# A change to a kernel

A Trainium2 kernel in Tile for eight cores. Each change is traced through the code before it is run; then its result is given, and at the end why.

## The inputs

From the reference program:

~~~python
D_MODEL = 1024
BATCH = 1
SEQ = 2048
DEPTH = 1
N_MIXERS = 4
EXPAND = 2
EXP_WIDTH = EXPAND * D_MODEL
CHUNK = 128
GM_HEADS = 8
GM_HEAD_DIM = EXP_WIDTH // GM_HEADS
CONV_WIDTH = 31
SHORT_CONV_WIDTH = 3
POOL_WINDOWS = (2, 4, 8, 16)
POOL_GROUP = EXP_WIDTH // len(POOL_WINDOWS)
EPS = 1e-6
N_GM = (DEPTH + 3) // N_MIXERS
N_CV = (DEPTH + 2) // N_MIXERS
N_SC = (DEPTH + 1) // N_MIXERS
N_PL = DEPTH // N_MIXERS
kernel_name = "hybrid_interleaved_conv_pool_gmlp_encoder"
_first_inputs = setup_float32
_narrow_inputs = setup_float32
~~~

The reference program's inputs, by name, type and shape, before any split over the cores:

~~~text
x: bfloat16 [1, 2048, 1024]
c: bfloat16 [1, 1024]
norm_g: bfloat16 [1, 1024]
ada_w: bfloat16 [1, 1024, 3072]
ada_b: bfloat16 [1, 3072]
gm_w_in: bfloat16 [1, 1024, 6144]
gm_ln_g: bfloat16 [1, 2048]
gm_ln_b: bfloat16 [1, 2048]
gm_sp_w: bfloat16 [1, 8, 128, 128]
gm_sp_b: bfloat16 [1, 8, 128]
gm_w_out: bfloat16 [1, 2048, 1024]
cv_w_in: bfloat16 [0, 1024, 6144]
cv_dw_w: bfloat16 [0, 31, 2048]
cv_dw_b: bfloat16 [0, 2048]
cv_ln_g: bfloat16 [0, 2048]
cv_ln_b: bfloat16 [0, 2048]
cv_w_out: bfloat16 [0, 2048, 1024]
sc_w_in: bfloat16 [0, 1024, 8192]
sc_conv_w: bfloat16 [0, 3, 2048]
sc_w_out: bfloat16 [0, 2048, 1024]
pl_w_in: bfloat16 [0, 1024, 4096]
pl_w: bfloat16 [0, 4, 512, 512]
pl_b: bfloat16 [0, 4, 512]
pl_scale: bfloat16 [0, 2048]
pl_w_out: bfloat16 [0, 2048, 1024]
final_g: bfloat16 [1024]
~~~

## The kernel

This version passes the check below.

~~~python
import concourse.bass as bass
from concourse import mybir
from concourse.libnrt import PhysicalAddress
from concourse.masks import make_identity
from concourse.replica_groups import get_dma_mask_from_physical, logical_to_physical_core_id
BF = mybir.dt.bfloat16
F32 = mybir.dt.float32
ACT = mybir.ActivationFunctionType
ALU = mybir.AluOpType
ENG = mybir.EngineType
ALL8 = ("core_a", "core_b", "hbm")
EPS = 1e-6
R = 32
G = 128 // R
N = 1024 // G
NP = 256 // R
def input_shard_spec():
    return {"x": (None, ALL8, None)}
def kernel(tc, ins, outs):
    nc = tc.nc
    out = outs[0]
    out2 = out[0] if len(out.shape) == 3 else out
    x = ins["x"][0]
    w_in = ins["gm_w_in"][0]
    w_out = ins["gm_w_out"][0]
    sp_w = ins["gm_sp_w"][0]
    ada_w = ins["ada_w"][0].rearrange("(k p) n -> p k n", p=128)
    ada_b = ins["ada_b"].rearrange("o (k p) -> (o k) p", p=128)
    def rows128(name):
        return ins[name].rearrange("o (k p) -> (o k) p", p=128)
    with (
        tc.sbuf_pool(name="cst", bufs=1) as cst,
        tc.sbuf_pool(name="wts", bufs=1) as wts,
        tc.sbuf_pool(name="act", bufs=1) as act,
        tc.sbuf_pool(name="tmp", bufs=3) as tmp,
        tc.psum_pool(name="ps", bufs=1) as ps,
        tc.manual_schedule(engines={ENG.PE, ENG.DVE, ENG.Activation, ENG.Pool, ENG.SP}),
    ):
        nc.scalar.preload_act_table(ACT.Silu)
        x_sb = [cst.tile([128, 1024], BF, name=f"x{t}", tag=f"x{t}") for t in range(2)]
        nc.sync.dma_start(out=x_sb[0][:], in_=x[0:128, :])
        nc.sync.dma_start(out=x_sb[1][:, 0:512], in_=x[128:256, 0:512])
        crow = cst.tile([8, 128], BF, name="crow")
        nc.sync.dma_start(out=crow[:], in_=rows128("c"))
        vec = cst.tile([42, 128], BF, name="vec")
        nc.sync.dma_start(out=vec[0:8, :], in_=rows128("norm_g"))
        nc.gpsimd.dma_start(out=vec[10:26, :], in_=rows128("gm_ln_g"))
        nc.gpsimd.dma_start(out=vec[26:42, :], in_=rows128("gm_ln_b"))
        pid_sp = nc.sync.partition_id()
        pid = nc.scalar.partition_id()
        ada_sb = [cst.tile([128, 4, 256], BF, name=f"ada{i}") for i in range(2)]
        for i in range(2):
            nc.scalar.dma_start(
                out=ada_sb[i][:], in_=ada_w[:, i * 4:(i + 1) * 4, bass.ds(pid * 256, 256)]
            )
        nc.scalar.dma_start(out=vec[8:10, :], in_=ada_b[bass.ds(pid * 2, 2), :])
        nc.scalar.dma_start(out=x_sb[1][:, 512:1024], in_=x[128:256, 512:1024])
        warm = cst.tile([128, 512], BF, name="warm")
        nc.vector.memset(warm[:], 0.0)
        mhalf = cst.tile([128, 2], F32, name="mhalf")
        nc.vector.memset(mhalf[:], -0.5)
        ones = cst.tile([128, 128], BF, name="ones")
        nc.vector.memset(ones[:], 1.0)
        epst = cst.tile([128, 1], F32, name="epst")
        nc.vector.memset(epst[:], EPS)
        ident = cst.tile([128, 128], BF, name="ident")
        make_identity(nc, ident[:])
        w4 = [wts.tile([128, 2, 512], BF, name=f"w4_{i}") for i in range(4)]
        w_sb = [
            None if j == 4 else wts.tile([128, 8, 512], BF, name=f"w{j}", tag=f"w{j}")
            for j in range(12)
        ]
        def w_src(j):
            return w_in[:, j * 512:(j + 1) * 512].rearrange("(k p) n -> p k n", p=128)
        spw_sb = cst.tile([64, 8, 256], BF, name="spw_sb", tag="spw")
        nc.sync.dma_start(
            out=spw_sb[:], in_=sp_w.rearrange("h (a two) q -> a h (two q)", two=2)
        )
        for i in range(1):
            nc.sync.dma_start(out=w4[i][:], in_=w_src(4)[:, 2 * i:2 * i + 2, :])
        mine = cst.tile([128, 2], F32, name="mine")
        every = cst.tile([128, 8, 2], F32, name="every")
        gmine = cst.tile([128, 1], F32, name="gmine")
        gevery = cst.tile([128, 8, 1], F32, name="gevery")
        rec = [cst.tile([128, 8, N], BF, name=f"rec{q}") for q in range(NP)]
        gv = [act.tile([128, 2048], BF, name=f"gv{t}") for t in range(2)]
        def warmup(n):
            for _ in range(n):
                d_ps = ps.tile([128, 512], F32, name="d_ps", tag="mm", bufs=4)
                nc.tensor.matmul(d_ps[:], lhsT=warm[:, 0:128], rhs=warm[:], start=True, stop=True)
        with tc.collective(
            replica_groups=[list(range(8))], shared_outs=[every[:], gevery[:]], sems=2,
        ) as cc:
            ss = cst.tile([128, 6], F32, name="ss")
            def square_act(t, lo, hi, col):
                nc.scalar.activation(
                    out=gv[0][:, t * 1024 + lo:t * 1024 + hi], in_=x_sb[t][:, lo:hi],
                    func=ACT.Square, scale=1.0 / 32, accum_out=ss[:, col:col + 1],
                )
            def square_dve(t, lo, hi, col):
                nc.vector.scalar_tensor_tensor(
                    gv[1][:, t * 1024 + lo:t * 1024 + hi], x_sb[t][:, lo:hi], 1.0 / 1024,
                    x_sb[t][:, lo:hi], op0=ALU.mult, op1=ALU.mult, accum_out=ss[:, col:col + 1],
                )
            rs = cst.tile([128, 2], F32, name="rs")
            dg = [cst.tile([128, 128], BF, name=f"dg{t}") for t in range(2)]
            square_act(0, 512, 1024, 0)
            square_dve(0, 0, 512, 1)
            square_dve(1, 0, 512, 2)
            nc.vector.scalar_tensor_tensor(
                rs[:, 0:1], ss[:, 0:1], EPS, ss[:, 1:2], op0=ALU.add, op1=ALU.add
            )
            nc.vector.tensor_scalar(ss[:, 5:6], ss[:, 2:3], EPS, None, op0=ALU.add)
            nc.gpsimd.tensor_tensor(rs[:, 0:1], rs[:, 0:1], mhalf[:, 0:1], op=ALU.pow)
            warmup(7)
            ct_ps = ps.tile([128, 8], BF, name="ct_ps", tag="mm", bufs=4)
            nc.tensor.transpose(ct_ps[:], crow[:], ident[0:8, 0:8])
            cact = cst.tile([128, 8], BF, name="cact")
            nc.scalar.activation(out=cact[:], in_=ct_ps[:], func=ACT.Silu)
            nc.scalar.preload_act_table(ACT.Gelu_apprx_tanh)
            warmup(3)
            vt_ps = ps.tile([128, 10], BF, name="vt_ps", tag="mm", bufs=4)
            nc.tensor.transpose(vt_ps[:], vec[0:10, :], ident[0:10, 0:10])
            cols = cst.tile([128, 10], F32, name="cols")
            nc.vector.tensor_copy(out=cols[:], in_=vt_ps[:])
            mod_ps = ps.tile([128, 2], F32, name="mod_ps", tag="mm", bufs=4)
            for k in range(8):
                for j in range(2):
                    go = nc.tensor.matmul(
                        mod_ps[:, j:j + 1],
                        lhsT=ada_sb[k // 4][:, k % 4, j * 128:(j + 1) * 128],
                        rhs=cact[:, k:k + 1], start=(k == 0 and j == 0), stop=(k == 7),
                        skip_group_check=True,
                    )
            nc.vector.tensor_scalar(dg[0][:], ident[:], rs[:, 0:1], None, op0=ALU.mult)
            nc.vector.tensor_tensor(mine[:], mod_ps[:], cols[:, 8:10], op=ALU.add)
            inc = cc.remote_dma_broadcast_einops(
                every[:], mine[:], remote_sem=cc.sems[0], repeat="R p f -> S p R f"
            )
            cc.wait_inc(cc.sems[0], inc, acquire=[every[:]])
            mod = every[:].rearrange("p r f -> p (r f)")
            square_act(1, 768, 1024, 3)
            square_dve(1, 512, 768, 4)
            nc.vector.scalar_tensor_tensor(
                rs[:, 1:2], ss[:, 4:5], ss[:, 5:6], ss[:, 3:4], op0=ALU.add, op1=ALU.add
            )
            nc.gpsimd.tensor_tensor(rs[:, 1:2], rs[:, 1:2], mhalf[:, 1:2], op=ALU.pow)
            nc.vector.tensor_scalar(dg[1][:], ident[:], rs[:, 1:2], None, op0=ALU.mult)
            xt = []
            for k2 in range(4):
                xt.append(ps.tile([128, 2, 256], F32, name="xt", tag=("sp", "acc")[k2 // 2], bufs=2))
            def normalise(t):
                for k in range(8):
                    nc.tensor.matmul(
                        xt[k % 2 + k // 4 * 2][:, k // 2 % 2, t * 128:(t + 1) * 128],
                        lhsT=x_sb[t][:, k * 128:(k + 1) * 128], rhs=dg[t][:], start=True, stop=True,
                    )
            normalise(0)
            spT = cst.tile([128, 8, 128], BF, name="spT")
            lcols = cst.tile([128, 42], F32, name="lcols")
            st_ps = ps.tile([128, 8, 128], BF, name="st_ps", tag="mm", bufs=4)
            for h in range(8):
                for b in range(2):
                    nc.tensor.transpose(
                        st_ps[:, h, b * 64:(b + 1) * 64],
                        spw_sb[:, h, b * 128:(b + 1) * 128], ident[0:64, 0:64],
                    )
            lt_ps = ps.tile([128, 42], BF, name="lt_ps", tag="mm", bufs=4)
            nc.tensor.transpose(lt_ps[:], vec[:], ident[0:42, 0:42])
            normalise(1)
            def gated(inst, after=None):
                tc.add_manual_dep(
                    inst.ins, (after or go).ins.name,
                    mybir.DependencyInfo(mybir.DependencyClass.Sync, mybir.DependencyReason.DATA),
                    reason="short messages go ahead of the bulk loads",
                )
            def load_w(j, half):
                ks = slice(half * 4, half * 4 + 4)
                gated(nc.sync.dma_start(out=w_sb[j][:, ks, :], in_=w_src(j)[:, ks, :]))
            for i in range(1, 4):
                gated(nc.sync.dma_start(out=w4[i][:], in_=w_src(4)[:, 2 * i:2 * i + 2, :]))
            load_w(5, 0)
            load_w(5, 1)
            load_w(6, 0)
            spb = cst.tile([128, 1024], BF, name="spb")
            gated(nc.sync.dma_start(
                out=spb[:], in_=ins["gm_sp_b"].rearrange("o h p -> (o h p)").partition_broadcast(128)))
            adag = cst.tile([128, 8, 128], BF, name="adag")
            gated(nc.sync.dma_start(out=adag[:], in_=ada_w[:, :, bass.ds(pid_sp * 128 + 2048, 128)]))
            grow = cst.tile([1, 128], BF, name="grow")
            gated(nc.sync.dma_start(out=grow[:], in_=ada_b[bass.ds(pid_sp + 16, 1), :]))
            load_w(6, 1)
            load_w(7, 0)
            load_w(7, 1)
            scl = cst.tile([128, 8], F32, name="scl")
            nc.vector.scalar_tensor_tensor(
                scl[:], mod[:, 8:16], 1.0, cols[:, 0:8], op0=ALU.add, op1=ALU.mult
            )
            hT = []
            for k in range(8):
                h = cst.tile([128, 256], BF, name=f"h{k}")
                src = xt[k % 2 + k // 4 * 2][:, k // 2 % 2, :]
                if k == 0:
                    for t in range(2):
                        sl = slice(t * 128, (t + 1) * 128)
                        nc.vector.tensor_scalar(
                            h[:, sl], src[:, sl], scl[:, k:k + 1], mod[:, k:k + 1],
                            op0=ALU.mult, op1=ALU.add,
                        )
                elif k % 2 == 0:
                    nc.vector.tensor_scalar(
                        h[:], src, scl[:, k:k + 1], mod[:, k:k + 1], op0=ALU.mult, op1=ALU.add
                    )
                else:
                    nc.scalar.activation(
                        out=h[:], in_=src, func=ACT.Identity, scale=scl[:, k:k + 1], bias=mod[:, k:k + 1]
                    )
                hT.append(h)
            nc.vector.tensor_copy(out=lcols[:], in_=lt_ps[:])
            nc.vector.tensor_copy(
                out=spT[:].rearrange("q h (a two) -> q h two a", two=2),
                in_=st_ps[:].rearrange("q h (two a) -> q h two a", two=2),
            )
            A = cst.tile([128, 16, 128], BF, name="A")
            def affine2():
                for b in range(2):
                    r_ps = ps.tile([128, 4, 128], F32, name="r_ps", tag="sp", bufs=2)
                    nc.tensor.matmul(
                        r_ps[:].rearrange("p h q -> p (h q)"), lhsT=ones[:],
                        rhs=spT[:, b * 4:(b + 1) * 4, :].rearrange("p h q -> p (h q)"),
                        start=True, stop=True,
                    )
                    for i in range(b * 8, b * 8 + 8):
                        nc.vector.scalar_tensor_tensor(
                            A[:, i, :], r_ps[:, i // 2 - b * 4, :], lcols[:, 26 + i:27 + i],
                            spb[:, (i // 2) * 128:(i // 2 + 1) * 128], op0=ALU.mult, op1=ALU.add,
                        )
            gm_done = []
            def gate_exchange():
                gm_ps = ps.tile([128, 1], F32, name="gm_ps", tag="acc", bufs=2)
                for k in range(8):
                    nc.tensor.matmul(
                        gm_ps[:], lhsT=adag[:, k, :], rhs=cact[:, k:k + 1],
                        start=(k == 0), stop=False,
                    )
                gm_done.append(nc.tensor.matmul(
                    gm_ps[:], lhsT=grow[:], rhs=ones[0:1, 0:1], start=False, stop=True
                ))
                nc.scalar.copy(out=gmine[:], in_=gm_ps[:])
                inc = cc.remote_dma_broadcast_einops(
                    gevery[:], gmine[:], remote_sem=cc.sems[1], repeat="R p f -> S p R f"
                )
                cc.wait_inc(cc.sems[1], inc, acquire=[gevery[:]])
            pm = cst.tile([128, 128], F32, name="pm")
            pmv = pm[:].rearrange("p (g r) -> p g r", r=R)
            idv = ident[:].rearrange("p (g r) -> p g r", r=R)
            psel = cst.tile([128, R], F32, name="psel")
            nc.gpsimd.tensor_copy(out=psel[:], in_=idv[:, 0, :])
            for g in range(1, G):
                nc.gpsimd.tensor_tensor(psel[:], psel[:], idv[:, g, :], op=ALU.add)
            for g in range(G):
                nc.gpsimd.tensor_copy(out=pmv[:, g, :], in_=psel[:])
            st = [act.tile([128, 4, 6], F32, name=f"st{t}") for t in range(2)]
            vhat = [act.tile([128, 2048], BF, name=f"vh{t}") for t in range(2)]
            rv = act.tile([128, 2], F32, name="rv")
            mv = [act.tile([128, 2], F32, name=f"mv{t}") for t in range(2)]
            for j in range(4):
                v_ps = [ps.tile([128, 512], F32, name="v_ps", tag="mm", bufs=4) for t in range(2)]
                for k in range(8):
                    for t in range(2):
                        nc.tensor.matmul(
                            v_ps[t][:], lhsT=hT[k][:, t * 128:(t + 1) * 128],
                            rhs=w4[k // 2][:, k % 2, :] if j == 0 else w_sb[4 + j][:, k, :],
                            start=(k == 0), stop=(k == 7),
                        )
                    if j == 2 and k == 1:
                        gate_exchange()
                        for jj in (0, 1, 2, 3, 8, 9, 10, 11):
                            gated(nc.sync.dma_start(out=w_sb[jj][:], in_=w_src(jj)), gm_done[0])
                for t in range(2):
                    sl = slice(j * 512, (j + 1) * 512)
                    nc.scalar.activation(out=gv[t][:, sl], in_=v_ps[t][:], func=ACT.Gelu_apprx_tanh)
                    nc.vector.bn_stats(out=st[t][:, j, :], in_=gv[t][:, sl])
                if j == 1:
                    affine2()
            for t in range(2):
                nc.vector.bn_aggr(out=mv[t][:], in_=st[t][:].rearrange("p a b -> p (a b)"))
                nc.vector.tensor_scalar(rv[:, t:t + 1], mv[t][:, 1:2], EPS, None, op0=ALU.add)
            nc.gpsimd.tensor_tensor(rv[:], rv[:], mhalf[:], op=ALU.pow)
            for t in range(2):
                nc.vector.tensor_scalar(
                    vhat[t][:], gv[t][:], mv[t][:, 0:1], rv[:, t:t + 1],
                    op0=ALU.subtract, op1=ALU.mult,
                )
        wo_sb = []
        for j in range(4):
            w = wts.tile([128, 4, 1024], BF, name=f"wo{j}", tag=f"w{4 + j}")
            gated(nc.sync.dma_start(
                out=w[:], in_=w_out[j * 512:(j + 1) * 512, :].rearrange("(k p) n -> p k n", p=128)
            ))
            wo_sb.append(w)
        fgq = cst.tile([128, N], BF, name="fgq")
        xqh = [
            cst.tile([128, NP // 2, N], BF, name="xq0", tag="x0"),
            cst.tile([128, NP // 2 - 1, N], BF, name="xq1"),
        ]
        for t in range(2):
            xr = x[t * 128:(t + 1) * 128, :].rearrange("(q r) (g n) -> g r q n", r=R, g=G)
            for g in range(G):
                pr = slice(g * R, (g + 1) * R)
                if t == 0:
                    gated(nc.sync.dma_start(
                        out=fgq[pr, :],
                        in_=ins["final_g"][g * N:(g + 1) * N].partition_broadcast(R)))
                gated(nc.sync.dma_start(
                    out=xqh[t][pr, :, :], in_=xr[g][:, 0:xqh[t].shape[1], :]))
        with tc.collective(
            replica_groups=[list(range(8))],
            shared_outs=[t[:] for t in rec], sems=NP,
        ) as cc:
            uT, uv = {}, {}
            def spatial(i):
                s_ps = ps.tile([128, 2, 128], F32, name="s_ps", tag="sp", bufs=2)
                for n in range(2):
                    nc.tensor.matmul(
                        s_ps[:, n, :], lhsT=vhat[n][:, i * 128:(i + 1) * 128],
                        rhs=spT[:, i // 2, :], start=True, stop=True,
                    )
                vs = tmp.tile([128, 2, 128], BF, name="vs")
                nc.vector.scalar_tensor_tensor(
                    vs[:], s_ps[:], lcols[:, 10 + i:11 + i],
                    A[:, i:i + 1, :].to_broadcast([128, 2, 128]), op0=ALU.mult, op1=ALU.add,
                )
                p = act.tile([128, 256], BF, name=f"uv{i}")
                nc.vector.tensor_tensor(
                    p[:], uT.pop(i)[:], vs[:].rearrange("p a b -> p (a b)"), op=ALU.mult
                )
                uv[i] = p
            def proj(i, w, func, dst):
                u_ps = ps.tile([128, 256], F32, name="u_ps", tag="mm", bufs=4)
                c0 = (i % 4) * 128
                for k in range(8):
                    nc.tensor.matmul(
                        u_ps[:], lhsT=w[:, k, c0:c0 + 128], rhs=hT[k][:],
                        start=(k == 0), stop=(k == 7),
                    )
                nc.scalar.activation(out=dst[:], in_=u_ps[:], func=func)
            diag = cst.tile([128, 8, 128], BF, name="diag", tag="spw")
            for k in range(8):
                nc.gpsimd.tensor_scalar(
                    diag[:, k, :], ident[:], gevery[:, k, :], None, op0=ALU.mult
                )
            LAG = 5
            for i in range(16):
                uT[i] = tmp.tile([128, 256], BF, name="uT", bufs=LAG + 2)
                proj(i, w_sb[i // 4], ACT.Gelu_apprx_tanh, uT[i])
                if i >= LAG:
                    spatial(i - LAG)
            gT = []
            for i in range(16):
                sz = tmp.tile([128, 256], BF, name="sz")
                proj(i, w_sb[8 + i // 4], ACT.Silu, sz)
                if i < LAG:
                    spatial(16 - LAG + i)
                g = uv[i]
                nc.vector.tensor_tensor(g[:], uv[i][:], sz[:], op=ALU.mult)
                gT.append(g)
                if i == 3:
                    gate = cst.tile([128, 1024], BF, name="gate")
                    dflat = diag[:].rearrange("p k q -> p (k q)")
                    for b in range(2):
                        sl = slice(b * 512, (b + 1) * 512)
                        g_ps = ps.tile([128, 512], F32, name="g_ps", tag="acc", bufs=2)
                        nc.tensor.matmul(
                            g_ps[:], lhsT=ones[:], rhs=dflat[:, sl], start=True, stop=True
                        )
                        nc.vector.tensor_copy(out=gate[:, sl], in_=g_ps[:])
                for c in {4: (0,), 5: (1,), 6: (2, 3), 7: (4,), 8: (5,), 9: (6, 7), 10: (8,),
                          11: (9,), 12: (10,), 13: (11, 12), 14: (13,), 15: (14, 15)}.get(i, ()):
                    w = wo_sb[c // 4][:, c % 4, :]
                    nc.vector.tensor_tensor(w, w, gate[:], op=ALU.mult)
            outv = out2.rearrange("(s q r) (g n) -> q g r s n", s=8, q=NP, g=G)
            nc.scalar.preload_act_table(ACT.Sqrt)
            state = {}
            LAST = NP - 1
            def total_of(q):
                sq = state[q][1]
                tot = ps.tile([128, 1], F32, name="tot", tag="sp", bufs=2)
                for g in range(G):
                    cs = slice(g * R, (g + 1) * R)
                    nc.tensor.matmul(
                        tot[cs, :], lhsT=pm[:, cs], rhs=sq[:], start=True, stop=True,
                        tile_position=(0, g * R),
                    )
                rms = tmp.tile([128, 1], F32, name="rms")
                nc.scalar.activation(
                    out=rms[:], in_=tot[:], func=ACT.Sqrt, scale=1.0 / 1024, bias=epst[:]
                )
                state[q] = (state[q][0], rms)
            def scale_out(q):
                r, rms = state[q]
                rp = tmp.tile([128, 1], F32, name="rp")
                nc.vector.reciprocal(rp[:], rms[:])
                nc.vector.tensor_scalar(rec[q][:, 0, :], r[:], rp[:], None, op0=ALU.mult)
            o_ps = {}
            def project(q, i):
                if q not in o_ps:
                    tag, bufs = (("acc", 2), ("acc", 2), ("mm", 4))[q % 3]
                    o_ps[q] = ps.tile([128, N], F32, name="o_ps", tag=tag, bufs=bufs)
                    if q == LAST:
                        rows = slice(q * R % 128, q * R % 128 + R)
                        for g in range(G):
                            nc.tensor.matmul(
                                o_ps[q][g * R:(g + 1) * R, :], lhsT=ident[:, rows],
                                rhs=x_sb[1][:, g * N:(g + 1) * N],
                                start=True, stop=False, tile_position=(0, g * R),
                            )
                for g in range(G):
                    nc.tensor.matmul(
                        o_ps[q][g * R:(g + 1) * R, :],
                        lhsT=gT[i][:, q * R:(q + 1) * R],
                        rhs=wo_sb[i // 4][:, i % 4, g * N:(g + 1) * N],
                        start=(i == 0 and q < LAST), stop=(i == 15), tile_position=(0, g * R),
                    )
            for q in range(2):
                for i in range(12):
                    project(q, i)
            for q in range(NP):
                for i in range(12 if q < 2 else 0, 16):
                    project(q, i)
                    if q == 2 and i == 7:
                        total_of(0)
                        scale_out(0)
                    if q > 1 and i == (13 if q == 2 else 9 if q < LAST else 8):
                        total_of(q - 1)
                        if q > 2:
                            scale_out(q - 1)
                if q < LAST:
                    r = tmp.tile([128, N], F32, name="r", bufs=2)
                    nc.vector.tensor_tensor(
                        r[:], o_ps[q][:], xqh[q * 2 // NP][:, q % (NP // 2), :], op=ALU.add
                    )
                else:
                    r = o_ps[q]
                if q == 2:
                    scale_out(q - 1)
                sq = tmp.tile([128, 1], F32, name="sq")
                junk2 = tmp.tile([128, N], BF, name="junk2", bufs=1)
                nc.scalar.activation(out=junk2[:], in_=r[:], func=ACT.Square, accum_out=sq[:])
                rf = tmp.tile([128, N], F32, name="rf", bufs=2)
                nc.vector.tensor_tensor(rf[:], r[:], fgq[:], op=ALU.mult)
                state[q] = (rf, sq)
            total_of(NP - 1)
            scale_out(NP - 1)
            for arm in tc.SwitchCoreId([ENG.Pool, ENG.SP], n=256):
                rank = arm.logical % 8
                if rank == 0:
                    cc.wait_entry_barrier(synchronizes=[rec[0][:]])
                    total = sum(
                        get_dma_mask_from_physical(
                            logical_to_physical_core_id(arm.logical + s, arm.node_id_4),
                            arm.pa.phys,
                        ).bit_count()
                        for s in range(1, 8)
                    )
                    for q in range(NP):
                        cc.wait_inc(cc.sems[q], total, acquire=[rec[q][:]])
                        for g in range(G):
                            nc.sync.dma_start(out=outv[q, g], in_=rec[q][g * R:(g + 1) * R, :, :])
                else:
                    tgt = logical_to_physical_core_id(arm.logical - rank, arm.node_id_4)
                    pa = PhysicalAddress.from_phys(tgt)
                    for q in range(NP):
                        cc.remote_dma(
                            rec[q][:, rank, :], rec[q][:, 0, :], remote_sem=cc.sems[q],
                            pid=pa.pnc, routing_id=pa.rid,
                            dma_engine_mask=get_dma_mask_from_physical(arm.pa.phys, tgt),
                        )
~~~

## The check

Each version is built for the chip and then run in the instruction-level simulator with its race detector on. The run must end, and the outputs must be finite and agree with the reference within bounds. A version can fail by a data race, a semaphore race, a deadlock, NaN or inf, wrong values, a read of memory that it has not written, or a refusal by the build. The simulator fills memory that was never written with NaN and refuses most reads of bytes that still belong to an earlier tile. Tile gives a tile its slot at its first write; tiles of one tag take their slots in the order in which the code first writes them, while other ready work may be reordered; a deadlock over slots is found when the kernel is built.

## Change 1, to the kernel above

~~~diff
--- before.py
+++ after.py
@@ -118,21 +118,25 @@
             cact = cst.tile([128, 8], BF, name="cact")
             nc.scalar.activation(out=cact[:], in_=ct_ps[:], func=ACT.Silu)
             nc.scalar.preload_act_table(ACT.Gelu_apprx_tanh)
-            warmup(3)
+            nc.vector.tensor_scalar(dg[0][:], ident[:], rs[:, 0:1], None, op0=ALU.mult)
+            warmup(2)
+            mod_ps = ps.tile([128, 2], F32, name="mod_ps", tag="mm", bufs=4)
+            def matvec(half):
+                for k in range(half * 4, half * 4 + 4):
+                    for j in range(2):
+                        last = nc.tensor.matmul(
+                            mod_ps[:, j:j + 1],
+                            lhsT=ada_sb[k // 4][:, k % 4, j * 128:(j + 1) * 128],
+                            rhs=cact[:, k:k + 1], start=(k == 0 and j == 0), stop=(k == 7),
+                            skip_group_check=True,
+                        )
+                return last
+            matvec(0)
             vt_ps = ps.tile([128, 10], BF, name="vt_ps", tag="mm", bufs=4)
-            nc.tensor.transpose(vt_ps[:], vec[0:10, :], ident[0:10, 0:10])
+            go1 = nc.tensor.transpose(vt_ps[:], vec[0:10, :], ident[0:10, 0:10])
             cols = cst.tile([128, 10], F32, name="cols")
             nc.vector.tensor_copy(out=cols[:], in_=vt_ps[:])
-            mod_ps = ps.tile([128, 2], F32, name="mod_ps", tag="mm", bufs=4)
-            for k in range(8):
-                for j in range(2):
-                    go = nc.tensor.matmul(
-                        mod_ps[:, j:j + 1],
-                        lhsT=ada_sb[k // 4][:, k % 4, j * 128:(j + 1) * 128],
-                        rhs=cact[:, k:k + 1], start=(k == 0 and j == 0), stop=(k == 7),
-                        skip_group_check=True,
-                    )
-            nc.vector.tensor_scalar(dg[0][:], ident[:], rs[:, 0:1], None, op0=ALU.mult)
+            go = matvec(1)
             nc.vector.tensor_tensor(mine[:], mod_ps[:], cols[:, 8:10], op=ALU.add)
             inc = cc.remote_dma_broadcast_einops(
                 every[:], mine[:], remote_sem=cc.sems[0], repeat="R p f -> S p R f"
@@ -145,14 +149,14 @@
                 rs[:, 1:2], ss[:, 4:5], ss[:, 5:6], ss[:, 3:4], op0=ALU.add, op1=ALU.add
             )
             nc.gpsimd.tensor_tensor(rs[:, 1:2], rs[:, 1:2], mhalf[:, 1:2], op=ALU.pow)
-            nc.vector.tensor_scalar(dg[1][:], ident[:], rs[:, 1:2], None, op0=ALU.mult)
-            xt = []
-            for k2 in range(4):
-                xt.append(ps.tile([128, 2, 256], F32, name="xt", tag=("sp", "acc")[k2 // 2], bufs=2))
+            xt = [
+                [ps.tile([128, 4, 128], F32, name="xt", tag=("sp", "acc")[t], bufs=2) for _ in range(2)]
+                for t in range(2)
+            ]
             def normalise(t):
                 for k in range(8):
                     nc.tensor.matmul(
-                        xt[k % 2 + k // 4 * 2][:, k // 2 % 2, t * 128:(t + 1) * 128],
+                        xt[t][k % 2][:, k // 2, :],
                         lhsT=x_sb[t][:, k * 128:(k + 1) * 128], rhs=dg[t][:], start=True, stop=True,
                     )
             normalise(0)
@@ -167,7 +171,6 @@
                     )
             lt_ps = ps.tile([128, 42], BF, name="lt_ps", tag="mm", bufs=4)
             nc.tensor.transpose(lt_ps[:], vec[:], ident[0:42, 0:42])
-            normalise(1)
             def gated(inst, after=None):
                 tc.add_manual_dep(
                     inst.ins, (after or go).ins.name,
@@ -178,7 +181,10 @@
                 ks = slice(half * 4, half * 4 + 4)
                 gated(nc.sync.dma_start(out=w_sb[j][:, ks, :], in_=w_src(j)[:, ks, :]))
             for i in range(1, 4):
-                gated(nc.sync.dma_start(out=w4[i][:], in_=w_src(4)[:, 2 * i:2 * i + 2, :]))
+                gated(
+                    nc.sync.dma_start(out=w4[i][:], in_=w_src(4)[:, 2 * i:2 * i + 2, :]),
+                    go1 if i == 1 else go,
+                )
             load_w(5, 0)
             load_w(5, 1)
             load_w(6, 0)
@@ -196,26 +202,34 @@
             nc.vector.scalar_tensor_tensor(
                 scl[:], mod[:, 8:16], 1.0, cols[:, 0:8], op0=ALU.add, op1=ALU.mult
             )
-            hT = []
-            for k in range(8):
-                h = cst.tile([128, 256], BF, name=f"h{k}")
-                src = xt[k % 2 + k // 4 * 2][:, k // 2 % 2, :]
-                if k == 0:
-                    for t in range(2):
-                        sl = slice(t * 128, (t + 1) * 128)
-                        nc.vector.tensor_scalar(
-                            h[:, sl], src[:, sl], scl[:, k:k + 1], mod[:, k:k + 1],
-                            op0=ALU.mult, op1=ALU.add,
-                        )
-                elif k % 2 == 0:
+            hT = [cst.tile([128, 256], BF, name=f"h{k}") for k in range(8)]
+            def modulate(t, k):
+                dst = hT[k][:, t * 128:(t + 1) * 128]
+                src = xt[t][k % 2][:, k // 2, :]
+                if k % 2 == 0:
                     nc.vector.tensor_scalar(
-                        h[:], src, scl[:, k:k + 1], mod[:, k:k + 1], op0=ALU.mult, op1=ALU.add
+                        dst, src, scl[:, k:k + 1], mod[:, k:k + 1], op0=ALU.mult, op1=ALU.add
                     )
                 else:
                     nc.scalar.activation(
-                        out=h[:], in_=src, func=ACT.Identity, scale=scl[:, k:k + 1], bias=mod[:, k:k + 1]
-                    )
-                hT.append(h)
+                        out=dst, in_=src, func=ACT.Identity, scale=scl[:, k:k + 1], bias=mod[:, k:k + 1]
+                    )
+            modulate(0, 0)
+            modulate(0, 1)
+            nc.vector.tensor_scalar(dg[1][:], ident[:], rs[:, 1:2], None, op0=ALU.mult)
+            v_first = [ps.tile([128, 512], F32, name="v_ps", tag="mm", bufs=4) for t in range(2)]
+            def v_mm(v_ps, j, k, t):
+                nc.tensor.matmul(
+                    v_ps[t][:], lhsT=hT[k][:, t * 128:(t + 1) * 128],
+                    rhs=w4[k // 2][:, k % 2, :] if j == 0 else w_sb[4 + j][:, k, :],
+                    start=(k == 0), stop=(k == 7),
+                )
+            for k in range(2):
+                v_mm(v_first, 0, k, 0)
+            normalise(1)
+            for t, k0 in ((1, 0), (0, 2), (1, 2), (0, 4), (1, 4), (0, 6), (1, 6)):
+                modulate(t, k0)
+                modulate(t, k0 + 1)
             nc.vector.tensor_copy(out=lcols[:], in_=lt_ps[:])
             nc.vector.tensor_copy(
                 out=spT[:].rearrange("q h (a two) -> q h two a", two=2),
@@ -265,15 +279,16 @@
             rv = act.tile([128, 2], F32, name="rv")
             mv = [act.tile([128, 2], F32, name=f"mv{t}") for t in range(2)]
             for j in range(4):
-                v_ps = [ps.tile([128, 512], F32, name="v_ps", tag="mm", bufs=4) for t in range(2)]
-                for k in range(8):
-                    for t in range(2):
-                        nc.tensor.matmul(
-                            v_ps[t][:], lhsT=hT[k][:, t * 128:(t + 1) * 128],
-                            rhs=w4[k // 2][:, k % 2, :] if j == 0 else w_sb[4 + j][:, k, :],
-                            start=(k == 0), stop=(k == 7),
-                        )
-                    if j == 2 and k == 1:
+                if j == 0:
+                    v_ps = v_first
+                else:
+                    v_ps = [ps.tile([128, 512], F32, name="v_ps", tag="mm", bufs=4) for t in range(2)]
+                order = [(k, t) for k in range(8) for t in range(2)]
+                if j == 0:
+                    order[:4] = [(0, 1), (1, 1)]
+                for k, t in order:
+                    v_mm(v_ps, j, k, t)
+                    if j == 2 and (k, t) == (1, 1):
                         gate_exchange()
                         for jj in (0, 1, 2, 3, 8, 9, 10, 11):
                             gated(nc.sync.dma_start(out=w_sb[jj][:], in_=w_src(jj)), gm_done[0])
~~~

### Trace

1. The hunks, in the diff's order.
 - Hunk 1: `dg[0]` moves ahead on DVE. `warmup(3)` becomes `warmup(2)`. The `mod_ps` matmuls become `matvec(0)` and `matvec(1)`, with the `vt_ps` transpose between them. `go1` names that transpose and `go` is the return of `matvec(1)`. Pool tag "mm".
 - Hunk 2: `dg[1]` leaves its place. `xt` becomes `xt[t][parity]`, each [128, 4, 128] F32, tag "sp" for t=0 and "acc" for t=1. `normalise` is reindexed.
 - Hunk 3: `normalise(1)` leaves its place.
 - Hunk 4: the load of `w4[1]` is gated on `go1` instead of `go`.
 - Hunk 5: `hT` is allocated up front and `modulate(t, k)` writes halves. `dg[1]` comes after two modulates, then `v_first`, two early v matmuls, `normalise(1)` and the other modulates.
 - Hunk 6: the v loop uses `v_first` and a shortened `order` at j=0. The `gate_exchange` test becomes `(k, t) == (1, 1)`.

2. Slots of tag "mm" (4 banks), counted by first write. `warmup(7)` takes 0,1,2,3,0,1,2; `ct_ps` takes 3; `warmup(2)` takes 0,1; `mod_ps` takes 2; `vt_ps` takes 3; `st_ps` 0; `lt_ps` 1; `v_first[0]` 3; `v_first[1]` 2. The j=1 pair then takes 0 and 1, and the j=2 pair takes 2 and 3.
 Each reuse needs its old readers. `vt_ps` waits for the `cact` activation, which `matvec(0)` has already waited for. `v_first[0]` waits for the `cols` copy, which is far upstream of `hT[0]`. `v_first[1]` waits for the `mine` add, which is also far upstream of `hT[0]`. The j=1 pair waits for the `spT` and `lcols` copies on DVE.

3. Does a wait in step 2 close a cycle, given that the engines run in program order? On DVE the `lcols` and `spT` copies follow all even modulates. The latest of those reads `xt[1][0]`, written by `normalise(1)`. On PE `normalise(1)` stands before every j=0 matmul except two, and long before j=1. The copies need nothing that PE issues later, so there is no cycle here.

4. PE around the early matmuls: `normalise(0)`, the `st_ps` and `lt_ps` transposes, `v_mm(v_first, 0, 0, 0)`, `v_mm(v_first, 0, 1, 0)`, `normalise(1)`, then the rest of j=0. The first early matmul waits for `modulate(0, 0)` on DVE and the second for `modulate(0, 1)` on Activation. Those need `xt[0]`, already written, plus `scl` and `mod`.
 `normalise(1)` needs `dg[1]`, which is on DVE right after `modulate(0, 0)`. It needs `rs[:, 1:2]` from the Pool `pow`, whose DVE input was issued earlier. DVE's next modulate, (1,0), needs `normalise(1)`, whose only DVE need is behind it on the queue. The chain runs forward throughout.

5. Does the exchange wait for something that now stands behind it? `mine` reads `mod_ps` and `cols`. `cols` needs the transpose of `vec[0:10, :]`, whose rows come from DMAs of `norm_g` and `ada_b`. The DVE queue before `mine` holds `dg[0]`, which needs the Pool `pow` on `rs[:, 0:1]`. That `pow` is ahead of the `wait_inc` in the code and depends on the squares and on `mhalf`. No peer's increment is needed before `mine`, so the ranks cannot wait on each other there. The increment and the wait on `cc.sems[0]` are unchanged.

6. Split accumulation in `mod_ps`. At k=0, j=0 the start flag clears the bank's written-bits, and j=1 finds its bit clear and overwrites. k=1..3 add; then `vt_ps` is transposed, then k=4..7 add. The Trainium skill's PSUM page says a 2-byte transpose clears its bank's bits as `first_mm` does. Would that wipe the half-finished sums? `vt_ps` is in slot 3 and `mod_ps` in slot 2; the clear covers only the output's bank. The second half adds properly. `stop=(k == 7)` still falls on the last two.

7. Is `vec` or `ada_sb` read too early? `matvec(0)` reads `ada_sb[0]` only (k // 4 = 0) and `matvec(1)` reads `ada_sb[1]`. Both are written by tracked DMAs. `cact` is written before `matvec(0)`.

8. `xt` layout: [128, 4, 128] F32 is 2048 bytes per partition, one bank. For k=0..7, `xt[t][k % 2][:, k // 2, :]` gives k=0 → tile 0 block 0, k=1 → tile 1 block 0, k=5 → tile 1 block 2, k=7 → tile 1 block 3. `modulate` uses the same expression. "sp" holds two and "acc" two, so four banks with the four of "mm" make eight.
 Each matmul has start and stop set. A later start clears bits of finished columns but leaves the data, and no later matmul adds to them.

9. Do two engines meet in one bank? Even k goes to DVE and reads `xt[t][0]`; odd k goes to Activation and reads `xt[t][1]`. These are distinct banks. `normalise(1)` writes the "acc" banks while DVE or Activation may read "sp" banks. The early matmuls write slot 3 of "mm" while `st_ps` and `lt_ps` sit in 0 and 1. PE's writes to a bank precede its first reader by a data dependence that Tile tracks. No collision is left.

10. Release of `xt`: `r_ps` in `affine2` (tag "sp") is first written after the j=1 matmuls, which need all of `hT`, hence all modulates. `gm_ps` (tag "acc") comes at j=2, likewise. Both pairs are free by then.

11. `hT` coverage: modulate calls are (0,0),(0,1), then (1,0),(1,1),(0,2),(0,3),(1,2),(1,3),(0,4),(0,5),(1,4),(1,5),(0,6),(0,7),(1,6),(1,7). That is all 16 halves, once each. The early matmuls read only `hT[0][:, 0:128]` and `hT[1][:, 0:128]`. `proj` later reads whole tiles, after j=0..3 have consumed them. The names `h0`..`h7` match the old ones, so the pool does not grow.
 Operands: an fp32 PSUM source, bf16 SBUF destination and [128,1] fp32 scalars in SBUF are legal for both engines.

12. The j=0 order: the list of 16 pairs starts (0,0),(0,1),(1,0),(1,1), and `order[:4] = [(0, 1), (1, 1)]` leaves 14, then (2,0),(2,1) up to (7,1). With the two early ones, each t gets k=0..7 once and ascending. `start` falls on (0,0) early and on (0,1) here, in different banks, and `normalise(1)` between k=1 and k=2 of t=0 writes the "acc" banks, so it leaves `v_first[0]`'s bits alone. For j=2 the full order runs and (1,1) is met once, so `gate_exchange` and the gated loads are issued once.

13. The gate on `w4[1]`: it waits for the transpose `go1` instead of the last matvec. The load fills a tile of its own that nothing read before; `v_mm` with k=2 reads it through the tracked dependence. The next SP load still waits for `go`, and PE reaches `go` without SP loads behind it. `go1.ins` needs a return of the same kind that `matmul` gives; the library's line is not printed.
 `gated` reads `go` when called, after `go = matvec(1)`.

14. `dg[0]` early: `ident` and `rs[:, 0:1]` are both written ahead of it in the code. `rs[:, 1:2]` is a separate column and is written before `dg[1]`.

15. No fault was found. The riskiest new access is the early `v_mm` into `v_first[0]` before `normalise(1)`, since it puts an open group and a slot wait between DVE, Activation and PE. It closes with `modulate(0, 0)`, `modulate(0, 1)` and the `dg[1]` line all standing before it. The forecast is a pass, with small doubt over the unseen return of `transpose`.

Verdict before the run: it passes the check (chance of passing: 89 in 100).

### Result

The version passed the check.

## Why change 1 passed

A near version read memory that it had not written, or went out of bounds:

~~~text
concourse.bass_interp.WorkerFailure: Worker process crashed during simulation: 1 (exit code 1), 2 (exit code 1), 5 (exit code 1), 6 (exit code 1), 7 (exit code 1), 8 (exit code 1)
Worker 1 raised RuntimeError: Attempt to read data for psum tensor xt_245 (id: 16) accessed memory that's uninitialized
(The other workers' errors are in this exception's `raised`, and on stderr.)
~~~

From that version to this one:

~~~diff
--- before.py
+++ after.py
@@ -218,5 +218,15 @@
             modulate(0, 1)
             nc.vector.tensor_scalar(dg[1][:], ident[:], rs[:, 1:2], None, op0=ALU.mult)
-            for t, k0 in ((0, 2), (1, 0), (1, 2), (0, 4), (1, 4), (0, 6), (1, 6)):
+            v_first = [ps.tile([128, 512], F32, name="v_ps", tag="mm", bufs=4) for t in range(2)]
+            def v_mm(v_ps, j, k, t):
+                nc.tensor.matmul(
+                    v_ps[t][:], lhsT=hT[k][:, t * 128:(t + 1) * 128],
+                    rhs=w4[k // 2][:, k % 2, :] if j == 0 else w_sb[4 + j][:, k, :],
+                    start=(k == 0), stop=(k == 7),
+                )
+            for k in range(2):
+                v_mm(v_first, 0, k, 0)
+            normalise(1)
+            for t, k0 in ((1, 0), (0, 2), (1, 2), (0, 4), (1, 4), (0, 6), (1, 6)):
                 modulate(t, k0)
                 modulate(t, k0 + 1)
@@ -270,16 +280,13 @@
             mv = [act.tile([128, 2], F32, name=f"mv{t}") for t in range(2)]
             for j in range(4):
-                v_ps = [ps.tile([128, 512], F32, name="v_ps", tag="mm", bufs=4) for t in range(2)]
+                if j == 0:
+                    v_ps = v_first
+                else:
+                    v_ps = [ps.tile([128, 512], F32, name="v_ps", tag="mm", bufs=4) for t in range(2)]
                 order = [(k, t) for k in range(8) for t in range(2)]
                 if j == 0:
-                    order[:4] = [(0, 0), (1, 0), (0, 1), (1, 1)]
-                for n, (k, t) in enumerate(order):
-                    if j == 0 and n == 2:
-                        normalise(1)
-                    nc.tensor.matmul(
-                        v_ps[t][:], lhsT=hT[k][:, t * 128:(t + 1) * 128],
-                        rhs=w4[k // 2][:, k % 2, :] if j == 0 else w_sb[4 + j][:, k, :],
-                        start=(k == 0), stop=(k == 7),
-                    )
+                    order[:4] = [(0, 1), (1, 1)]
+                for k, t in order:
+                    v_mm(v_ps, j, k, t)
                     if j == 2 and (k, t) == (1, 1):
                         gate_exchange()
~~~

The change splits each `xt` bank set by half, so `modulate(1, k)` reads tiles that only `normalise(1)` fills. The place most easily broken is therefore where `normalise(1)` stands against the loop of modulates. Here it is called after the two early `v_mm` calls and before `for t, k0 in ((1, 0), (0, 2), ...)`, so every `xt[1]` read follows its write in the code, and Tile orders it.

The near version ran that loop, with `(1, 0)` second, and called `normalise(1)` only later, inside the v loop at `if j == 0 and n == 2`. `modulate(1, 0)` then read `xt[1][0]` with no write before it in the code, so no dependence held it back. The message names PSUM tensor `xt_245` as uninitialized; the message does not give the index, but it can only be one of the two `xt[1]` tiles, since `normalise(0)` fills both `xt[0]` tiles ahead of every modulate in both versions.

The rule comes from the code and the message: a read is ordered only after writes that the code issues before it. To call `normalise(1)` before the modulates and still start t=0 early, the first two v matmuls had to move up too, hence `v_first` and the 14-entry `order`. DVE issues `modulate(0, 0)` and the `dg[1]` line before `modulate(1, 0)`, so PE's wait chain runs forward.

On a chip. No chip run of this version is shown, and a pass in the simulator leaves that open.

The trace in hindsight. The forecast was right. Steps 3 and 4 decided it by naming `normalise(1)` as the writer of `xt[1]` and tracing the PE and DVE order, but the trace ranked the early `v_mm` as riskiest and never asked what happens if a t=1 modulate precedes `normalise(1)`. Step 4 is false in "whose only DVE need is behind it on the queue": that need, the `dg[1]` line, is issued ahead of `modulate(1, 0)`. The pair of slots that `v_first` takes (2 and 3), the 16 modulates and the 14 remaining pairs recount correctly. Step 13 left the return of `transpose` open; the build accepting `go1.ins` settles it.

To carry over. When a producer call and its consumers are moved apart in a split-half reordering, check for each half that the call writing the PSUM tile stands in the code before the first read of that half; a later call creates no dependence for an earlier read.
